# A change to a kernel

A Trainium2 kernel in Tile for eight cores. Each change is traced through the code before it is run; then its result is given, and at the end why.

## The inputs

From the reference program:

~~~python
D_MODEL = 2048
BATCH = 1
SEQ = 512
DEPTH = 2
NORM_EPS = 1e-6
BLOCK = 128
LRU_WIDTH = 1024
LRU_BLOCKS = 8
LRU_BLOCK_DIM = LRU_WIDTH // LRU_BLOCKS
CONV_WIDTH = 4
LRU_C = 8.0
SWA_Q_HEADS = 16
SWA_KV_HEADS = 2
SWA_HEAD_DIM = 64
SWA_GROUP = SWA_Q_HEADS // SWA_KV_HEADS
SWA_WIDTH = SWA_Q_HEADS * SWA_HEAD_DIM
SWA_KV_WIDTH = SWA_KV_HEADS * SWA_HEAD_DIM
WINDOW = 128
EVEN_SPLITS = [LRU_WIDTH, LRU_WIDTH, SWA_WIDTH, SWA_KV_WIDTH, SWA_KV_WIDTH, SWA_WIDTH]
EVEN_IN = sum(EVEN_SPLITS)
EVEN_MIX = LRU_WIDTH + SWA_WIDTH
MLA_HEADS = 8
MLA_Q_RANK = 768
MLA_KV_RANK = 512
MLA_NOPE = 128
MLA_ROPE = 64
MLA_V = 128
MLA_WIDTH = MLA_HEADS * MLA_V
ROPE_THETA = 10000.0
DIFF_HEADS = 8
DIFF_QK = 64
DIFF_V = 2 * DIFF_QK
DIFF_QK_WIDTH = DIFF_HEADS * 2 * DIFF_QK
DIFF_WIDTH = DIFF_HEADS * DIFF_V
DIFF_LAYER_IDX = 1
DIFF_LAMBDA_INIT = 0.8 - 0.6 * math.exp(-0.3 * DIFF_LAYER_IDX)
ODD_IN = sum(ODD_SPLITS)
ODD_MIX = MLA_WIDTH + DIFF_WIDTH
~~~

The reference program's inputs, by name, type and shape, before any split over the cores:

~~~text
x: bfloat16 [1, 512, 2048]
norm_gains: bfloat16 [2, 2048]
final_norm_gain: bfloat16 [2048]
l0_w_in: bfloat16 [2048, 4352]
l0_conv_w: bfloat16 [4, 1024]
l0_conv_b: bfloat16 [1024]
l0_gate_x_w: bfloat16 [8, 128, 128]
l0_gate_x_b: bfloat16 [8, 128]
l0_gate_a_w: bfloat16 [8, 128, 128]
l0_gate_a_b: bfloat16 [8, 128]
l0_lru_lambda: bfloat16 [1024]
l0_sinks: bfloat16 [16]
l0_w_out: bfloat16 [2048, 2048]
l1_w_in: bfloat16 [2048, 6464]
l1_q_norm: bfloat16 [768]
l1_w_uq: bfloat16 [768, 1536]
l1_kv_norm: bfloat16 [512]
l1_w_ukv: bfloat16 [512, 2048]
l1_lambda_q1: bfloat16 [64]
l1_lambda_k1: bfloat16 [64]
l1_lambda_q2: bfloat16 [64]
l1_lambda_k2: bfloat16 [64]
l1_subln: bfloat16 [128]
l1_w_out: bfloat16 [2048, 2048]
~~~

## The kernel

This version passes the check below. Parts that the changes do not touch are left out, as marked.

~~~python
import math
import ml_dtypes
import numpy as np
import concourse.bass as bass
from concourse import mybir
from concourse.replica_groups import get_cc_xor_peer_info
AL = mybir.AluOpType
AF = mybir.ActivationFunctionType
AX = mybir.AxisListType
BF = mybir.dt.bfloat16
F16 = mybir.dt.float16
F32 = mybir.dt.float32
I32 = mybir.dt.int32
ALLC = ("core_a", "core_b", "hbm")
LAMBDA_INIT = 0.8 - 0.6 * math.exp(-0.3)
NEG = -1e9
def input_shard_spec():
    return {
        "final_norm_gain": (ALLC,),
        "l0_conv_w": (None, ALLC),
        "l0_conv_b": (ALLC,),
        "l0_gate_x_w": (ALLC, None, None),
# ... lines 23 to 63 left out
def kernel(tc, ins, outs):
# ... lines 65 to 74 left out
    with tc.sbuf_pool(name="sb", bufs=1) as sb, tc.psum_pool(name="ps", bufs=1) as ps:
        def TB(shape, dt, name):
            return sb.tile(shape, dt, name=name)
        p0c = tc.sbuf_pool(name="p0", bufs=1)
        p0 = p0c.__enter__()
        def T0(shape, dt, name):
            return p0.tile(shape, dt, name=name)
        def PA(name, dt=F32):
            return ps.tile([128, 512], dt, name=name, tag="A", bufs=4)
        def PS(name, dt=F32):
            return ps.tile([128, 512 if dt == F32 else 1024], dt, name=name, tag="S", bufs=2)
        def PT(name, dt=F32):
            return ps.tile([128, 512 if dt == F32 else 1024], dt, name=name, tag="T", bufs=2)
# ... lines 88 to 102 left out
        def ldx(j):
            nc.sync.dma_start(xn[:, :, 256 * j:256 * j + 256], x_d[:, :, 256 * j:256 * j + 256])
# ... lines 105 to 119 left out
        wga = TB([128, 128], BF, "wga")
        nc.gpsimd.dma_start(wgx[:], ins["l0_gate_x_w"][0])
        nc.gpsimd.dma_start(wga[:], ins["l0_gate_a_w"][0])
        rows = TB([1, 1024], BF, "rows")
        nc.gpsimd.dma_start(rows[0:1, 160:162], ins["l0_sinks"][None, :])
        wlg = T0([128, 16, 128], BF, "wlg")
        nc.sync.dma_start(wlg[:], w0[:, :, bass.ds(pid * 128 + 1024, 128)])
        wsg = T0([128, 16, 128], BF, "wsg")
        nc.sync.dma_start(wsg[:], w0[:, :, bass.ds(pid * 128 + 3328, 128)])
        nc.sync.dma_start(rows[0:1, 0:96], ins["l1_q_norm"][None, :])
        nc.sync.dma_start(rows[0:1, 96:160], ins["l1_kv_norm"][None, :])
        nc.sync.dma_start(rows[0:1, 256:512], ins["final_norm_gain"][None, :])
        for i, n in enumerate(("l1_lambda_q1", "l1_lambda_k1", "l1_lambda_q2", "l1_lambda_k2")):
            nc.sync.dma_start(rows[0:1, 512 + 64 * i:576 + 64 * i], ins[n][None, :])
        xo = T0([128, 4, 256], BF, "xo")
        nc.sync.dma_start(xo[:], x_d[:, :, bass.ds(pid * 256, 256)])
        g1r = TB([2, 128], BF, "g1r")
        nc.sync.dma_start(g1r[:], ins["norm_gains"][1].rearrange("(r c) -> r c", c=128)[bass.ds(pid * 2, 2), :])
        wo0 = T0([128, 16, 256], BF, "wo0")
        nc.sync.dma_start(wo0[:], ins["l0_w_out"][:].rearrange("(k p) c -> p k c", p=128))
        wlat = TB([128, 16, 168], BF, "wlat")
        nc.sync.dma_start(wlat[:, :, 0:96], w1[:, :, bass.ds(pid * 96, 96)])
        nc.sync.dma_start(wlat[:, :, 96:160], w1[:, :, bass.ds(pid * 64 + 768, 64)])
        nc.sync.dma_start(wlat[:, :, 160:168], w1[:, :, bass.ds(pid * 8 + 1280, 8)])
        wl1 = {n: sb.tile([128, 16, 128], BF, name="w_" + n) for n in ("dq", "dk", "dv", "mg", "dg")}
        wl1_off = {"dq": 2368, "dk": 3392, "dv": 4416, "mg": 1344, "dg": 5440}
        wuq = TB([128, 6, 256], BF, "wuq")
        wukv = TB([128, 4, 256], BF, "wukv")
        wo1 = TB([128, 16, 256], BF, "wo1")
        sel = TB([96, 258], F16, "sel")
        def gated(dst, src, after):
            if after is not None:
                idx = tuple([slice(0, 1)] + [0] * (len(dst.shape) - 2) + [slice(0, 1)])
                nc.gpsimd.tensor_copy(dst[idx], after)
            nc.sync.dma_start(dst, src)
        def load_w1(n, after):
            gated(wl1[n][:], w1[:, :, bass.ds(pid * 128 + wl1_off[n], 128)], after)
        load_w1("dq", None)
        load_w1("dk", None)
        ya_all = TB([128, 8, 512], F16, "ya_all")
        yb_all = TB([128, 8, 512], F16, "yb_all")
# ... lines 161 to 166 left out
        yd_all = ya_all
        rcv = [hxf[t // 2][:, 2064 * (t % 2):2064 * (t % 2) + 2064].bitcast(F32).rearrange("p (r f) -> p r f", r=8) for t in range(4)]
        for h in hxf:
            nc.gpsimd.memset(h[:, 4096:4128], 0.0)
        identh = TB([128, 128], F16, "identh")
        onesf = TB([128, 128], F32, "onesf")
        onesb = TB([128, 128], BF, "onesb")
        mhalf = TB([128, 4], F32, "mhalf")
        p1_box = []
        def rsq(v, n, name, scale):
            vv = sb.tile([128, n], F32, name=name + "_v")
            nc.vector.tensor_scalar(vv[:], v, scale, 1e-6, op0=AL.mult, op1=AL.add)
            y = sb.tile([128, n], F32, name=name + "_y")
            nc.gpsimd.tensor_tensor(y[:], vv[:], mhalf[:, 0:n], op=AL.pow)
            return y
        def bcast_cols(col, name):
            hl = sb.tile([128, 2, 4], BF, name=name + "_hl")
            nc.gpsimd.tensor_copy(hl[:, 0, :], col)
            nc.gpsimd.tensor_tensor(hl[:, 1, :], col, hl[:, 0, :], op=AL.subtract)
            p = PT(name + "_p")
            for t in range(4):
                for e in range(2):
                    nc.tensor.matmul(p[:, 128 * t:128 * t + 128], lhsT=hl[:, e, t:t + 1].to_broadcast([128, 128]), rhs=identb, start=(e == 0), stop=(e == 1))
            r = (p1_box[0] if p1_box else sb).tile([128, 512], F32, name=name)
            nc.scalar.copy(r[:], p[:])
            return r
        with tc.manual_schedule(engines={mybir.EngineType.PE, mybir.EngineType.Pool}), tc.collective(
            replica_groups=groups,
            shared_outs=[t[:] for t in (ya_all, yb_all, hxf[0], hxf[1], ssq_all, gq, gkv, g3)],
            sems=20,
        ) as cc:
            sems = iter(cc.sems)
            def allgather(dst, src, pattern, **sizes):
                s = next(sems)
                inc = cc.remote_dma_broadcast_einops(dst, src, remote_sem=s, repeat=pattern, sizes=sizes or None)
                cc.wait_inc(s, inc, acquire=[dst])
            queue = []
            def push(cost, fn):
                queue.append((cost, fn))
            def fill(n):
                while queue and (n > 0 or queue[0][0] == 0):
                    c, fn = queue.pop(0)
                    fn()
                    n -= c
            def drain():
                fill(10 ** 6)
            def mm_t(dst, w, kt, rhs, st, sp):
                nc.tensor.matmul(dst[:], lhsT=w[:, kt, :], rhs=rhs, start=st, stop=sp)
            epsc = TB([128, 1], F32, "epsc")
            nc.vector.memset(epsc[:], 1e-6)
            nc.gpsimd.memset(mhalf[:], -0.5)
            nc.vector.memset(onesf[:], 1.0)
# ... lines 219 to 229 left out
            sp4 = TB([128, 2], F32, "sp4")
            nc.scalar.activation(sp4[:, 0:1], lamc[:], AF.Softplus, scale=-1.0)
            nc.scalar.activation(sqj[:, 0:1], sp4[:, 0:1], AF.Sqrt)
            nc.vector.tensor_scalar(sp4[:, 1:2], sp4[:, 0:1], -4.0, None, op0=AL.mult)
            nc.vector.tensor_scalar(sp4[:, 0:1], sp4[:, 0:1], 4.0, None, op0=AL.mult)
# ... lines 235 to 251 left out
            def zx(kt):
                mm_t(pzx, wx, kt, hT[:, kt, :], kt == 0, kt == 15)
# ... lines 254 to 289 left out
            inv0 = TB([128, 4], F32, "inv0")
            nc.scalar.activation(inv0[:], ss0[:], AF.Sqrt, bias=epsc[:, 0:1], scale=1.0 / 2048)
            r0 = TB([128, 4], F32, "r0")
            nc.vector.reciprocal(r0[:], inv0[:])
            pzkv, pzq = PA("pzkv"), PA("pzq")
            for t in range(4):
                for k4 in range(4):
                    def f(t=t, k4=k4):
                        for kt in range(4 * k4, 4 * k4 + 4):
                            nc.tensor.matmul(pzkv[:, 128 * t:128 * t + 128], lhsT=hT[:, kt, 128 * t:128 * t + 128], rhs=wkv[:, kt, :], start=(kt == 0), stop=(kt == 15))
                    push(1, f)
            kk = T0([128, 4, 128], F16, "kk")
            def kv_out():
                zkv = pzkv[:].rearrange("p (t c) -> p t c", t=4)
                r0b = r0[:].unsqueeze(2).to_broadcast([128, 4, 64])
                nc.vector.tensor_tensor(kk[:, :, 0:64], zkv[:, :, 0:64], r0b, op=AL.mult)
                nc.vector.tensor_tensor(vz[:, :, 0, 0:64], zkv[:, :, 64:128], r0b, op=AL.mult)
                nc.gpsimd.tensor_copy(kk[:, :, 64:128], kk[:, :, 0:64])
                nc.gpsimd.tensor_copy(vz[:, :, 1, 64:128], vz[:, :, 0, 0:64])
            push(0, kv_out)
            def k_tr():
                ktp = PT("ktp", F16)
                for t in range(4):
                    nc.tensor.transpose(ktp[:, 128 * t:128 * t + 128], kk[:, t, :], identh[:])
                nc.scalar.copy(kz[0:64, 0, :], ktp[0:64, 0:512])
                nc.vector.tensor_copy(kz[64:128, 1, :], ktp[64:128, 0:512])
            fill(7)
            rb0 = bcast_cols(r0[:], "rb0")
            nc.vector.tensor_tensor(xin[:, 3:515], pzx[:], rb0[:], op=AL.mult)
            nc.scalar.activation(sqj[:, 0:1], rb0[:, 0:1], AF.Tanh)
            qT = T0([128, 512], F16, "qT")
            for kt in range(16):
                push(1, lambda kt=kt: mm_t(pzq, wq, kt, hT[:, kt, :], kt == 0, kt == 15))
                if kt == 5:
                    push(1, k_tr)
            push(0, lambda: nc.vector.scalar_tensor_tensor(qT[:], pzq[:], 0.125, rb0[:], op0=AL.mult, op1=AL.mult))
            fill(7)
            pcv = PT("pcv")
            for i in range(4):
                nc.tensor.matmul(pcv[:], lhsT=cdg[:, i, :], rhs=xin[:, i:i + 512], start=(i == 0), stop=(i == 3))
            xc = T0([128, 512], F16, "xc")
            nc.scalar.activation(xc[:], pcv[:], AF.Identity, bias=prc[:, 20:21])
            fill(5)
            pgi, pgr = PA("pgi"), PA("pgr")
            nc.tensor.matmul(pgr[:], lhsT=wga[:], rhs=xc[:], start=True, stop=True)
            nc.tensor.matmul(pgi[:], lhsT=wgx[:], rhs=xc[:], start=True, stop=True)
            ti = T0([128, 512], F32, "ti")
            tr = T0([128, 512], F32, "tr")
            nc.scalar.activation(tr[:], pgr[:], AF.Tanh, bias=prc[:, 35:36], scale=0.5)
            la = T0([128, 512], F32, "la")
            lt = T0([128, 512], F32, "lt")
            nc.scalar.activation(la[:], tr[:], AF.Exp, bias=sp4[:, 1:2], scale=sp4[:, 1:2])
            nc.scalar.activation(lt[:], tr[:], AF.Tanh, bias=sp4[:, 0:1], scale=sp4[:, 0:1])
            nc.scalar.activation(ti[:], pgi[:], AF.Tanh, bias=prc[:, 34:35], scale=0.5)
            a2 = T0([128, 512], F32, "a2")
            nc.gpsimd.tensor_tensor(a2[:], la[:], la[:], op=AL.mult)
            nc.vector.scalar_tensor_tensor(a2[:], a2[:], 1.0, lt[:], op0=AL.add, op1=AL.mult)
            nc.scalar.activation(a2[:], a2[:], AF.Sqrt, scale=0.25)
            uu = T0([128, 512], F32, "uu")
            nc.vector.scalar_tensor_tensor(uu[:], ti[:], 1.0, xc[:], op0=AL.add, op1=AL.mult)
            nc.vector.tensor_tensor(uu[:], uu[:], a2[:], op=AL.mult)
            hh = T0([128, 512], F32, "hh")
            nc.vector.tensor_tensor_scan(hh[:], la[:], uu[:], 0.0, op0=AL.mult, op1=AL.add)
            drain()
            pzl, pzs = PA("pzl"), PA("pzs")
            gl, tl = T0([128, 512], F32, "gl"), T0([128, 512], F32, "tl")
            ya = T0([128, 512], F16, "ya")
            for kt in range(16):
                push(1, lambda kt=kt: mm_t(pzl, wlg, kt, hT[:, kt, :], kt == 0, kt == 15))
            def ya_out():
                nc.vector.tensor_tensor(gl[:], pzl[:], rb0[:], op=AL.mult)
                nc.scalar.activation(tl[:], gl[:], AF.Tanh, scale=0.5)
                nc.vector.scalar_tensor_tensor(gl[:], tl[:], 1.0, gl[:], op0=AL.add, op1=AL.mult)
                nc.vector.scalar_tensor_tensor(ya[:], hh[:], 0.5, gl[:], op0=AL.mult, op1=AL.mult)
                allgather(ya_all[:], ya[:], "R p f -> S p R f")
            push(0, ya_out)
            for kt in range(16):
                push(1, lambda kt=kt: mm_t(pzs, wsg, kt, hT[:, kt, :], kt == 0, kt == 15))
            gs, ts_ = lt, tr
            def gs_out():
                nc.vector.tensor_tensor(gs[:], pzs[:], rb0[:], op=AL.mult)
                nc.scalar.activation(ts_[:], gs[:], AF.Tanh, scale=0.5)
                nc.vector.scalar_tensor_tensor(gs[:], ts_[:], 1.0, gs[:], op0=AL.add, op1=AL.mult)
            push(0, gs_out)
            pw = T0([128, 4, 2, 256], F16, "pw")
            pwT = T0([128, 4, 4, 128], F16, "pwT")
# ... lines 376 to 395 left out
            def swa_tr(n):
                tpp = PT("tpp", F16)
                lo = 0 if n else 128
                for h in range(2):
                    for b in range(lo // 128, 2):
                        nc.tensor.transpose(tpp[:, 256 * h + 128 * b:256 * h + 128 * b + 128], pw[:, n, h, 128 * b:128 * b + 128], identh[:])
                if n:
                    nc.scalar.copy(pwT[:, n, :, :].rearrange("p a b -> p (a b)"), tpp[:, 0:512])
                else:
                    for h in range(2):
                        nc.vector.tensor_copy(pwT[:, n, 2 * h + 1, :], tpp[:, 256 * h + 128:256 * h + 256])
            def swa_pv(n):
                todo = [(h, b) for h in range(2) for b in range(0 if n else 1, 2)]
                for i, (h, b) in enumerate(todo):
                    nc.tensor.matmul(po[:, 128 * n:128 * n + 128], lhsT=vz[:, n - 1 + b, h, :], rhs=pwT[:, n, 2 * h + b, :], start=(i == 0), stop=(i == len(todo) - 1))
            px = {}
            def px_res(m):
                px[m] = PA("px%d" % m)
                for t in range(4):
                    nc.tensor.matmul(px[m][:, 128 * t:128 * t + 128], lhsT=xo[:, t, 128 * m:128 * m + 128], rhs=identb, start=(t == 0), stop=False)
            def px_a(m, r):
                nc.tensor.matmul(px[m][:], lhsT=wo0[:, r, 128 * m:128 * m + 128], rhs=ya_all[:, r, :], start=False, stop=False)
# ... lines 418 to 467 left out
            for m in range(2):
                for r in range(8):
                    nc.tensor.matmul(px[m][:], lhsT=wo0[:, 8 + r, 128 * m:128 * m + 128], rhs=yb_all[:, r, :], start=False, stop=(r == 7))
                nc.vector.scalar_tensor_tensor(h1[:, m, :], px[m][:], prc[:, 32 + m:33 + m], rb0[:], op0=AL.mult, op1=AL.mult)
                nc.scalar.activation(sq1[:, m, :], px[m][:], AF.Square)
                allgather(hx[m], h1[:, m, :], "R p f -> S p R f")
# ... lines 474 to 478 left out
            allgather(ssq_all[:], sqr[:], "R p f -> S (R p) f")
            load_w1("dg", h1[0:1, 1, 0:1])
            dkz = TB([128, 2, 512], F16, "dkz")
            nc.gpsimd.memset(dkz[:], 0.0)
# ... lines 483 to 486 left out
            def T1(shape, dt, name):
                return p1.tile(shape, dt, name=name)
# ... lines 489 to 493 left out
            def latd(t):
                return plat[t // 2][:, 168 * (t % 2):168 * (t % 2) + 168]
            def nat(m, r, dst, w, n, per):
                for t in range(4):
                    nc.tensor.matmul(dst(t), lhsT=hx[m][:, r, 128 * t:128 * t + 128], rhs=w[:, 2 * r + m, :n],
                                     start=(m == 0 and r == 0 and t % per == 0), stop=(m == 1 and r == 7 and t % per == per - 1))
            def tra(m, r, dst, w):
                mm_t(dst, w, 2 * r + m, hx[m][:, r, :], m == 0 and r == 0, m == 1 and r == 7)
            def lat_m(m):
                for r in range(8):
                    nat(m, r, latd, wlat, 168, 2)
            def dv_m(m, r):
                if m == 0 and r == 0:
                    pdv["p"] = PA("pdv")
                nat(m, r, lambda t: pdv["p"][:, 128 * t:128 * t + 128], wl1["dv"], 128, 4)
            sc_m = 192.0 ** -0.5
            lat_m(0)
            for r in range(8):
                tra(0, r, pdq, wl1["dq"])
            for r in range(8):
                tra(0, r, pdk, wl1["dk"])
            ps1 = PT("ps1")
            for t in range(4):
                nc.tensor.matmul(ps1[:, t:t + 1], lhsT=ssq_all[:, 128 * t:128 * t + 128], rhs=onesf[0:8, 0:1], start=True, stop=True)
            r1 = rsq(ps1[:, 0:4], 4, "nr1", 1.0 / 2048)
            r1s, r1h = T1([128, 4], F32, "r1s"), T1([128, 4], F32, "r1h")
            nc.gpsimd.tensor_tensor(r1s[:], r1[:], inv0[:], op=AL.mult)
            nc.gpsimd.tensor_scalar(r1h[:], r1s[:], 0.5, None, op0=AL.mult)
            lat_m(1)
            for r in range(4):
                tra(1, r, pdq, wl1["dq"])
            rb1 = bcast_cols(r1s[:], "rb1")
            for r in range(4, 8):
                tra(1, r, pdq, wl1["dq"])
            gated(wuq[:, :, 0:192], ins["l1_w_uq"][:].rearrange("(p t) c -> p t c", t=6), r1s[0:1, 1:2])
            gated(wukv[:], ins["l1_w_ukv"][:].rearrange("(p t) c -> p t c", t=4), r1s[0:1, 2:3])
            gated(csq[:], csq_d[:], r1s[0:1, 0:1])
            gated(tk[:], tk_d[:], r1s[0:1, 1:2])
            gated(sel[:], sel_d[:], r1s[0:1, 2:3])
            nc.gpsimd.tensor_copy(wuq[:, :, 192:224], wuq[:, :, 160:192])
            nc.gpsimd.tensor_copy(wuq[:, :, 224:256], wuq[:, :, 128:160])
            lath = T1([128, 4, 172], F16, "lath")
            lss = T1([128, 4, 2], F32, "lss")
            lsj = T1([128, 96], BF, "lsj")
            for t in range(4):
                nc.vector.scalar_tensor_tensor(lath[:, t, 0:160], latd(t)[:, 0:160], r1s[:, t:t + 1], gbc[:, 0:160], op0=AL.mult, op1=AL.mult)
            for t in range(4):
                nc.scalar.activation(lsj[:, 0:96], latd(t)[:, 0:96], AF.Square, scale=r1s[:, t:t + 1], accum_out=lss[:, t, 0:1])
                nc.scalar.activation(lsj[:, 0:64], latd(t)[:, 96:160], AF.Square, scale=r1s[:, t:t + 1], accum_out=lss[:, t, 1:2])
            for i in range(2):
                nc.vector.tensor_tensor(lath[:, 2 * i:2 * i + 2, 160:168], plat[i][:, 0:336].rearrange("p (t c) -> p t c", t=2)[:, :, 160:168],
                                        r1s[:, 2 * i:2 * i + 2].unsqueeze(2).to_broadcast([128, 2, 8]), op=AL.mult)
            lh = lath[:, :, 168:172].rearrange("p t (a b) -> p t a b", b=2)
            nc.vector.tensor_copy(lh[:, :, :, 0], lss[:])
# ... lines 548 to 557 left out
            for r in range(4, 8):
                tra(1, r, pdk, wl1["dk"])
            nc.vector.scalar_tensor_tensor(dqT[:], pdq[:], 0.125, rb1[:], op0=AL.mult, op1=AL.mult)
            for c in range(2):
                hs = slice(64 * c, 64 * c + 64)
                nc.vector.tensor_tensor(dkz[hs, c, :], pdk[hs, :], rb1[hs, :], op=AL.mult)
            dv = T1([128, 4, 128], F16, "dv")
            for m in range(2):
                for r in range(8):
                    push(1, lambda m=m, r=r: dv_m(m, r))
            push(0, lambda: nc.vector.tensor_tensor(dv[:], pdv["p"][:].rearrange("p (t c) -> p t c", t=4), r1s[:].unsqueeze(2).to_broadcast([128, 4, 128]), op=AL.mult))
            def lat_b():
                tplb = PT("tplb", F16)
                for t in range(4):
                    nc.tensor.transpose(tplb[0:76, 128 * t:128 * t + 128], lath[:, t, 96:172], identh[:])
                nc.scalar.copy(sB[:], tplb[0:76, 0:512])
                allgather(gkv[:], sB[0:64, :], "R (i t) s -> S (R i) t s", t=4)
                allgather(g3[:], sB[64:76, :], "R p s -> S (R p) s")
            pdg = PA("pdg")
            for m in range(2):
                for r in range(8):
                    push(1, lambda m=m, r=r: nat(m, r, lambda t: pdg[:, 128 * t:128 * t + 128], wl1["dg"], 128, 4))
            gd, td = T1([128, 4, 128], F32, "gd"), T1([128, 4, 128], F32, "td")
            def gd_out():
                for t in range(4):
                    nc.scalar.activation(td[:, t, :], pdg[:, 128 * t:128 * t + 128], AF.Tanh, scale=r1h[:, t:t + 1])
                nc.vector.scalar_tensor_tensor(gd[:], td[:], 1.0, pdg[:].rearrange("p (t c) -> p t c", t=4), op0=AL.add, op1=AL.mult)
            push(0, gd_out)
            pqn, pqr, pkn, pvm, pmg = {}, {}, {}, {}, {}
            qn, qr, kn, krT = (T1([128, 512], F16, n) for n in ("qn", "qr", "kn", "krT"))
            vm = T1([128, 4, 128], F16, "vm")
            rr = {}
            gm, tm = T1([128, 512], F32, "gm"), T1([128, 512], F32, "tm")
            def stats():
                psl = PT("psl")
                for t in range(4):
                    nc.tensor.matmul(psl[:, 2 * t:2 * t + 2], lhsT=g3[:, 128 * t:128 * t + 128], rhs=sel[:, 256:258], start=True, stop=True)
                lsv = T1([128, 2, 4], F32, "lsv")
                pslv = psl[:, 0:8].rearrange("p (t a) -> p t a", a=2)
                nc.vector.tensor_scalar(lsv[:, 0, :], pslv[:, :, 0], 1.0 / 768, 1e-6, op0=AL.mult, op1=AL.add)
                nc.vector.tensor_scalar(lsv[:, 1, :], pslv[:, :, 1], 1.0 / 512, 1e-6, op0=AL.mult, op1=AL.add)
                rr["rqk"] = T1([128, 8], F32, "rqk")
                nc.gpsimd.tensor_tensor(rr["rqk"][:, 4:8], lsv[:, 1, :], mhalf[:], op=AL.pow)
                nc.gpsimd.tensor_tensor(rr["rqk"][:, 0:4], lsv[:, 0, :], mhalf[:], op=AL.pow)
            def stats_b():
                rr["k"] = bcast_cols(rr["rqk"][:, 4:8], "rbk")
            krc = T1([96, 2, 512], F16, "krc")
            def kr_pre():
                nc.gpsimd.tensor_tensor(krc[:, 0, :], g3[:], tk[:, 0:512], op=AL.mult)
                nc.gpsimd.tensor_tensor(krc[:, 1, :], g3[:], tk[:, 512:1024], op=AL.mult)
            def kr():
                pkr = PT("pkr")
                nc.tensor.matmul(pkr[:], lhsT=sel[:, 0:128], rhs=krc[:, 0, :], start=True, stop=False)
                nc.tensor.matmul(pkr[:], lhsT=sel[:, 128:256], rhs=krc[:, 1, :], start=False, stop=True)
                nc.scalar.copy(krT[:], pkr[:])
            def up(box, name, w, c0, g, t, nt):
                if t == 0:
                    box["p"] = PA(name)
                nc.tensor.matmul(box["p"][:], lhsT=w[:, t, c0:c0 + 128], rhs=g[:, t, :], start=(t == 0), stop=(t == nt - 1))
            for t in range(6):
                push(1, lambda t=t: up(pqn, "pqn", wuq, 0, gq, t, 6))
            push(0, lambda: nc.scalar.mul(qn[:], pqn["p"][:], sc_m))
            for t in range(4):
                push(1, lambda t=t: up(pkn, "pkn", wukv, 0, gkv, t, 4))
            push(1, stats_b)
            push(0, lambda: nc.vector.tensor_tensor(kn[:], pkn["p"][:], rr["k"][:], op=AL.mult))
            for t in range(6):
                push(1, lambda t=t: up(pqr, "pqr", wuq, 128, gq, t, 6))
            push(0, lambda: nc.vector.scalar_tensor_tensor(qr[:], pqr["p"][:], sc_m, csq[:], op0=AL.mult, op1=AL.mult))
            push(1, kr)
            for m in range(2):
                for r in range(8):
                    def f(m=m, r=r):
                        if m == 0 and r == 0:
                            pmg["p"] = PA("pmg")
                        tra(m, r, pmg["p"], wl1["mg"])
                    push(1, f)
            def gm_out():
                nc.vector.tensor_tensor(gm[:], pmg["p"][:], rb1[:], op=AL.mult)
                nc.scalar.activation(tm[:], gm[:], AF.Tanh, scale=0.5)
                nc.vector.scalar_tensor_tensor(gm[:], tm[:], 1.0, gm[:], op0=AL.add, op1=AL.mult)
            push(0, gm_out)
            for s_ in range(4):
                def f(s_=s_):
                    if s_ == 0:
                        pvm["p"] = PA("pvm")
                    for t in range(4):
                        nc.tensor.matmul(pvm["p"][:, 128 * s_:128 * s_ + 128], lhsT=gkv[:, t, 128 * s_:128 * s_ + 128], rhs=wukv[:, t, 128:256], start=(t == 0), stop=(t == 3))
                push(1, f)
            push(0, lambda: nc.vector.tensor_tensor(vm[:], pvm["p"][:].rearrange("p (t c) -> p t c", t=4), rr["rqk"][:, 4:8].unsqueeze(2).to_broadcast([128, 4, 128]), op=AL.mult))
            pod = {}
            pd_ = T1([128, 2, 4, 512], F16, "pd_")
            std = T1([128, 4, 8], F32, "std")
            aT = T1([128, 4, 512], F16, "aT")
            od = T1([128, 4, 128], F32, "od")
            odq = T1([128, 128], F32, "odq")
            def diff_sc(i):
                n = 128 * (i + 1)
                sc2 = []
                for c in range(2):
                    sc = PS("scd")
                    sc2.append(sc)
                    nc.tensor.matmul(sc[:, 0:n], lhsT=dqT[:, 128 * i:128 * i + 128], rhs=dkz[:, c, 0:n], start=True, stop=False)
                    nc.tensor.matmul(sc[:, n - 128:n], lhsT=identb, rhs=cb[:, 256:384], start=False, stop=True)
                    nc.vector.tensor_reduce(std[:, i, c:c + 1], sc[:, 0:n], axis=AX.X, op=AL.max, negate=True)
                    nc.scalar.activation(pd_[:, c, i, 0:n], sc[:, 0:n], AF.Exp, bias=std[:, i, c:c + 1], accum_out=std[:, i, 2 + c:3 + c])
                nc.vector.reciprocal(std[:, i, 4:6], std[:, i, 2:4])
                nc.vector.scalar_tensor_tensor(std[:, i, 6:7], std[:, i, 5:6], nlam[:, 0:1], std[:, i, 2:3], op0=AL.mult, op1=AL.mult)
                nc.vector.scalar_tensor_tensor(pd_[:, 0, i, 0:n], pd_[:, 1, i, 0:n], std[:, i, 6:7], pd_[:, 0, i, 0:n], op0=AL.mult, op1=AL.add)
            def diff_tr(i):
                n = 128 * (i + 1)
                tpd = PT("tpd", F16)
                for b in range(i + 1):
                    nc.tensor.transpose(tpd[:, 128 * b:128 * b + 128], pd_[:, 0, i, 128 * b:128 * b + 128], identh[:])
                nc.scalar.copy(aT[:, i, 0:n], tpd[:, 0:n])
            def diff_pv(i):
                if not pod:
                    pod["p"] = PA("pod")
                for b in range(i + 1):
                    nc.tensor.matmul(pod["p"][:, 128 * i:128 * i + 128], lhsT=aT[:, i, 128 * b:128 * b + 128], rhs=dv[:, b, :], start=(b == 0), stop=(b == i))
                nc.vector.tensor_scalar(od[:, i, :], pod["p"][:, 128 * i:128 * i + 128], std[:, i, 4:5], None, op0=AL.mult)
                nc.scalar.activation(odq[:], od[:, i, :], AF.Square, scale=128.0 ** -0.5, accum_out=std[:, i, 7:8])
                nc.gpsimd.tensor_scalar(std[:, i, 7:8], std[:, i, 7:8], 1e-6, None, op0=AL.add)
                nc.gpsimd.tensor_tensor(rd[:, i:i + 1], std[:, i, 7:8], mhalf[:, 0:1], op=AL.pow)
                nc.gpsimd.tensor_tensor(rd[:, i:i + 1], rd[:, i:i + 1], r1s[:, i:i + 1], op=AL.mult)
            rd = T1([128, 4], F32, "rd")
            ydn = T1([128, 4, 128], F16, "ydn")
            yd = [T1([128, 128], F16, "yd%d" % t) for t in range(4)]
            yd_t = yd_all[:].rearrange("p r f -> p (r f)").rearrange("p (t r f) -> p t r f", t=4, r=8)
            def ydn_out(i):
                nc.vector.scalar_tensor_tensor(ydn[:, i, :], od[:, i, :], rd[:, i:i + 1], gd[:, i, :], op0=AL.mult, op1=AL.mult)
            def yd_out(i):
                tpy = PT("tpy", F16)
                nc.tensor.transpose(tpy[:, 0:128], ydn[:, i, :], identh[:])
                nc.scalar.activation(yd[i][:], tpy[:, 0:128], AF.Copy, scale=subl[:, 0:1])
                allgather(yd_t[:, i], yd[i][:], "R p f -> S p R f")
            pm = T1([128, 4, 512], F16, "pm")
            pmT = T1([128, 4, 512], F16, "pmT")
            stm = T1([128, 4, 4], F32, "stm")
            yc = [T1([128, 128], F16, "yc%d" % t) for t in range(4)]
            yc_t = yb_all[:].rearrange("p r f -> p (r f)").rearrange("p (t r f) -> p t r f", t=4, r=8)
            pf = {}
            def mla_sc(i):
                n = 128 * (i + 1)
                q0 = slice(128 * i, 128 * i + 128)
                sc = PS("scm")
                nc.tensor.matmul(sc[:, 0:n], lhsT=qn[:, q0], rhs=kn[:, 0:n], start=True, stop=False)
                nc.tensor.matmul(sc[:, 0:n], lhsT=qr[:, q0], rhs=krT[:, 0:n], start=False, stop=False)
                nc.tensor.matmul(sc[:, n - 128:n], lhsT=identb, rhs=cb[:, 256:384], start=False, stop=True)
                nc.vector.tensor_reduce(stm[:, i, 0:1], sc[:, 0:n], axis=AX.X, op=AL.max, negate=True)
                nc.vector.tensor_tensor(stm[:, i, 0:1], stm[:, i, 0:1], rr["rqk"][:, i:i + 1], op=AL.mult)
                nc.scalar.activation(pm[:, i, 0:n], sc[:, 0:n], AF.Exp, bias=stm[:, i, 0:1], scale=rr["rqk"][:, i:i + 1], accum_out=stm[:, i, 1:2])
                nc.vector.reciprocal(stm[:, i, 1:2], stm[:, i, 1:2])
                nc.vector.tensor_scalar(pm[:, i, 0:n], pm[:, i, 0:n], stm[:, i, 1:2], None, op0=AL.mult)
            def mla_tr(i):
                n = 128 * (i + 1)
                tpm = PT("tpm", F16)
                for b in range(i + 1):
                    nc.tensor.transpose(tpm[:, 128 * b:128 * b + 128], pm[:, i, 128 * b:128 * b + 128], identh[:])
                nc.scalar.copy(pmT[:, i, 0:n], tpm[:, 0:n])
            def mla_pv(i):
                q0 = slice(128 * i, 128 * i + 128)
                poc = PT("poc")
                for b in range(i + 1):
                    nc.tensor.matmul(poc[:, 0:128], lhsT=vm[:, b, :], rhs=pmT[:, i, 128 * b:128 * b + 128], start=(b == 0), stop=(b == i))
                nc.vector.scalar_tensor_tensor(yc[i][:], poc[:, 0:128], 0.5, gm[:, q0], op0=AL.mult, op1=AL.mult)
                allgather(yc_t[:, i], yc[i][:], "R p f -> S p R f")
            def pf_d(t, r4):
                tt = slice(128 * t, 128 * t + 128)
                if r4 == 0:
                    pf[t] = PA("pf%d" % t)
                    for m in range(2):
                        nc.tensor.matmul(pf[t][:, 128 * m:128 * m + 128], lhsT=x1b[:, m, tt], rhs=identb, start=(m == 0), stop=False)
                for r in range(4 * r4, 4 * r4 + 4):
                    nc.tensor.matmul(pf[t][:, 0:256], lhsT=yd_t[:, t, r, :], rhs=wo1[:, 8 + r, :], start=False, stop=False)
            out_d = out[0].rearrange("(t p) d -> t p d", p=128)
            snd = [rcv[t][:, 0, :] for t in range(4)]
            def gather_to_rank0(t):
                s = next(sems)
                for arm in tc.SwitchCoreId([mybir.EngineType.Pool], n=128):
                    rank = arm.logical % 8
                    if rank:
                        peer = get_cc_xor_peer_info(arm.logical, rank)
                        cc.remote_dma(rcv[t][:, rank, :], snd[t], remote_sem=s, pid=peer.peer_pid,
                                      routing_id=peer.peer_routing_id, dma_engine_mask=peer.peer_dma_mask)
                    else:
                        total = 0
                        for r in range(1, 8):
                            total += get_cc_xor_peer_info(arm.logical + r, r).peer_dma_mask.bit_count()
                        cc.wait_inc(s, total, acquire=[rcv[t]])
            fsq = T1([128, 256], F32, "fsq")
            fst = T1([128, 4], F32, "fst")
            def fin(t):
                for r in range(8):
                    nc.tensor.matmul(pf[t][:, 0:256], lhsT=yc_t[:, t, r, :], rhs=wo1[:, r, :], start=False, stop=(r == 7))
                nc.vector.tensor_tensor(snd[t][:, 0:128].bitcast(BF), pf[t][:, 0:256], gbc[:, 256:512], op=AL.mult)
                nc.scalar.activation(fsq[:], pf[t][:, 0:256], AF.Square, accum_out=snd[t][:, 128:129])
                gather_to_rank0(t)
            def fin_b(t):
                nc.vector.tensor_reduce(fst[:, t:t + 1], rcv[t][:, :, 128], axis=AX.X, op=AL.add)
                rf = T1([128, 1], F32, "rf%d" % t)
                nc.scalar.activation(rf[:], fst[:, t:t + 1], AF.Sqrt, bias=epsc[:, 0:1], scale=1.0 / 2048)
                nc.vector.reciprocal(rf[:], rf[:])
                ob = p1.tile([128, 8, 256], BF, name="ob%d" % t)
                nc.vector.tensor_scalar(ob[:], rcv[t][:, :, 0:128].bitcast(BF), rf[:, 0:1], None, op0=AL.mult)
                nc.sync.dma_start(out_d[t], ob[:].rearrange("p r c -> p (r c)"))
            fill(3)
            lat_b()
            fill(2)
            diff_sc(3)
            fill(6)
            diff_sc(2)
            load_w1("mg", pd_[0:1, 0, 2, 0:1])
            gated(wo1[:], ins["l1_w_out"][:].rearrange("(k p) c -> p k c", p=128), pd_[0:1, 1, 2, 0:1])
            fill(6)
            diff_tr(3)
            stats()
            kr_pre()
            fill(5)
            diff_pv(3)
            diff_sc(1)
            fill(5)
            diff_tr(2)
            fill(5)
            diff_pv(2)
            diff_sc(0)
            fill(4)
            diff_tr(1)
            fill(4)
            ydn_out(3)
            diff_pv(1)
            diff_tr(0)
            fill(2)
            yd_out(3)
            fill(2)
            ydn_out(2)
            diff_pv(0)
            fill(4)
            yd_out(2)
            ydn_out(1)
            fill(4)
            ydn_out(0)
            mla_sc(3)
            mla_sc(2)
            fill(4)
            yd_out(1)
            fill(4)
            yd_out(0)
            fill(4)
            mla_tr(3)
            mla_sc(1)
            fill(4)
            mla_tr(2)
            mla_sc(0)
            drain()
            nc.scalar.activation(fsq[:, 0:1], stm[:, 0, 1:2], AF.Sqrt)
            pf_d(3, 0)
            pf_d(3, 1)
            mla_tr(1)
            mla_pv(3)
            pf_d(2, 0)
            mla_pv(2)
            mla_tr(0)
            mla_pv(1)
            pf_d(2, 1)
            mla_pv(0)
            pf_d(1, 0)
            pf_d(1, 1)
            with tc.manual_schedule(engines={mybir.EngineType.PE, mybir.EngineType.Pool, mybir.EngineType.DVE, mybir.EngineType.Activation}):
                fin(3)
                fin(2)
                pf_d(0, 0)
                pf_d(0, 1)
                fin(1)
                fin_b(3)
                fin(0)
                fin_b(2)
                fin_b(1)
                fin_b(0)
            p1c.__exit__(None, None, None)
~~~

## The check

Each version is built for the chip and then run in the instruction-level simulator with its race detector on. The run must end, and the outputs must be finite and agree with the reference within bounds. A version can fail by a data race, a semaphore race, a deadlock, NaN or inf, wrong values, a read of memory that it has not written, or a refusal by the build. The simulator fills memory that was never written with NaN and refuses most reads of bytes that still belong to an earlier tile. Tile gives a tile its slot at its first write; tiles of one tag take their slots in the order in which the code first writes them, while other ready work may be reordered; a deadlock over slots is found when the kernel is built.

## Change 1, to the kernel above

~~~diff
--- before.py
+++ after.py
@@ -179,10 +179,12 @@
             y = sb.tile([128, n], F32, name=name + "_y")
             nc.gpsimd.tensor_tensor(y[:], vv[:], mhalf[:, 0:n], op=AL.pow)
             return y
-        def bcast_cols(col, name):
+        def split_cols(col, name):
             hl = sb.tile([128, 2, 4], BF, name=name + "_hl")
             nc.gpsimd.tensor_copy(hl[:, 0, :], col)
             nc.gpsimd.tensor_tensor(hl[:, 1, :], col, hl[:, 0, :], op=AL.subtract)
+            return hl
+        def bcast_cols(hl, name):
             p = PT(name + "_p")
             for t in range(4):
                 for e in range(2):
@@ -314,7 +316,7 @@
                 nc.scalar.copy(kz[0:64, 0, :], ktp[0:64, 0:512])
                 nc.vector.tensor_copy(kz[64:128, 1, :], ktp[64:128, 0:512])
             fill(7)
-            rb0 = bcast_cols(r0[:], "rb0")
+            rb0 = bcast_cols(split_cols(r0[:], "rb0"), "rb0")
             nc.vector.tensor_tensor(xin[:, 3:515], pzx[:], rb0[:], op=AL.mult)
             nc.scalar.activation(sqj[:, 0:1], rb0[:, 0:1], AF.Tanh)
             qT = T0([128, 512], F16, "qT")
@@ -518,11 +520,12 @@
             r1 = rsq(ps1[:, 0:4], 4, "nr1", 1.0 / 2048)
             r1s, r1h = T1([128, 4], F32, "r1s"), T1([128, 4], F32, "r1h")
             nc.gpsimd.tensor_tensor(r1s[:], r1[:], inv0[:], op=AL.mult)
+            hl1 = split_cols(r1s[:], "rb1")
             nc.gpsimd.tensor_scalar(r1h[:], r1s[:], 0.5, None, op0=AL.mult)
             lat_m(1)
             for r in range(4):
                 tra(1, r, pdq, wl1["dq"])
-            rb1 = bcast_cols(r1s[:], "rb1")
+            rb1 = bcast_cols(hl1, "rb1")
             for r in range(4, 8):
                 tra(1, r, pdq, wl1["dq"])
             gated(wuq[:, :, 0:192], ins["l1_w_uq"][:].rearrange("(p t) c -> p t c", t=6), r1s[0:1, 1:2])
@@ -598,9 +601,10 @@
                 nc.vector.tensor_scalar(lsv[:, 1, :], pslv[:, :, 1], 1.0 / 512, 1e-6, op0=AL.mult, op1=AL.add)
                 rr["rqk"] = T1([128, 8], F32, "rqk")
                 nc.gpsimd.tensor_tensor(rr["rqk"][:, 4:8], lsv[:, 1, :], mhalf[:], op=AL.pow)
+                rr["hlk"] = split_cols(rr["rqk"][:, 4:8], "rbk")
                 nc.gpsimd.tensor_tensor(rr["rqk"][:, 0:4], lsv[:, 0, :], mhalf[:], op=AL.pow)
             def stats_b():
-                rr["k"] = bcast_cols(rr["rqk"][:, 4:8], "rbk")
+                rr["k"] = bcast_cols(rr["hlk"], "rbk")
             krc = T1([96, 2, 512], F16, "krc")
             def kr_pre():
                 nc.gpsimd.tensor_tensor(krc[:, 0, :], g3[:], tk[:, 0:512], op=AL.mult)
@@ -632,11 +636,12 @@
                             pmg["p"] = PA("pmg")
                         tra(m, r, pmg["p"], wl1["mg"])
                     push(1, f)
-            def gm_out():
+            def gm_a():
                 nc.vector.tensor_tensor(gm[:], pmg["p"][:], rb1[:], op=AL.mult)
                 nc.scalar.activation(tm[:], gm[:], AF.Tanh, scale=0.5)
+            def gm_b():
                 nc.vector.scalar_tensor_tensor(gm[:], tm[:], 1.0, gm[:], op0=AL.add, op1=AL.mult)
-            push(0, gm_out)
+            push(0, gm_a)
             for s_ in range(4):
                 def f(s_=s_):
                     if s_ == 0:
@@ -661,6 +666,8 @@
                     nc.tensor.matmul(sc[:, n - 128:n], lhsT=identb, rhs=cb[:, 256:384], start=False, stop=True)
                     nc.vector.tensor_reduce(std[:, i, c:c + 1], sc[:, 0:n], axis=AX.X, op=AL.max, negate=True)
                     nc.scalar.activation(pd_[:, c, i, 0:n], sc[:, 0:n], AF.Exp, bias=std[:, i, c:c + 1], accum_out=std[:, i, 2 + c:3 + c])
+            def diff_mx(i):
+                n = 128 * (i + 1)
                 nc.vector.reciprocal(std[:, i, 4:6], std[:, i, 2:4])
                 nc.vector.scalar_tensor_tensor(std[:, i, 6:7], std[:, i, 5:6], nlam[:, 0:1], std[:, i, 2:3], op0=AL.mult, op1=AL.mult)
                 nc.vector.scalar_tensor_tensor(pd_[:, 0, i, 0:n], pd_[:, 1, i, 0:n], std[:, i, 6:7], pd_[:, 0, i, 0:n], op0=AL.mult, op1=AL.add)
@@ -707,6 +714,8 @@
                 nc.vector.tensor_reduce(stm[:, i, 0:1], sc[:, 0:n], axis=AX.X, op=AL.max, negate=True)
                 nc.vector.tensor_tensor(stm[:, i, 0:1], stm[:, i, 0:1], rr["rqk"][:, i:i + 1], op=AL.mult)
                 nc.scalar.activation(pm[:, i, 0:n], sc[:, 0:n], AF.Exp, bias=stm[:, i, 0:1], scale=rr["rqk"][:, i:i + 1], accum_out=stm[:, i, 1:2])
+            def mla_mx(i):
+                n = 128 * (i + 1)
                 nc.vector.reciprocal(stm[:, i, 1:2], stm[:, i, 1:2])
                 nc.vector.tensor_scalar(pm[:, i, 0:n], pm[:, i, 0:n], stm[:, i, 1:2], None, op0=AL.mult)
             def mla_tr(i):
@@ -753,77 +762,86 @@
                 nc.vector.tensor_tensor(snd[t][:, 0:128].bitcast(BF), pf[t][:, 0:256], gbc[:, 256:512], op=AL.mult)
                 nc.scalar.activation(fsq[:], pf[t][:, 0:256], AF.Square, accum_out=snd[t][:, 128:129])
                 gather_to_rank0(t)
+            rf = [T1([128, 1], F32, "rf%d" % t) for t in range(4)]
             def fin_b(t):
                 nc.vector.tensor_reduce(fst[:, t:t + 1], rcv[t][:, :, 128], axis=AX.X, op=AL.add)
-                rf = T1([128, 1], F32, "rf%d" % t)
-                nc.scalar.activation(rf[:], fst[:, t:t + 1], AF.Sqrt, bias=epsc[:, 0:1], scale=1.0 / 2048)
-                nc.vector.reciprocal(rf[:], rf[:])
+                nc.scalar.activation(rf[t][:], fst[:, t:t + 1], AF.Sqrt, bias=epsc[:, 0:1], scale=1.0 / 2048)
+            def fin_c(t):
+                nc.vector.reciprocal(rf[t][:], rf[t][:])
                 ob = p1.tile([128, 8, 256], BF, name="ob%d" % t)
-                nc.vector.tensor_scalar(ob[:], rcv[t][:, :, 0:128].bitcast(BF), rf[:, 0:1], None, op0=AL.mult)
+                nc.vector.tensor_scalar(ob[:], rcv[t][:, :, 0:128].bitcast(BF), rf[t][:, 0:1], None, op0=AL.mult)
                 nc.sync.dma_start(out_d[t], ob[:].rearrange("p r c -> p (r c)"))
-            fill(3)
-            lat_b()
-            fill(2)
-            diff_sc(3)
-            fill(6)
-            diff_sc(2)
-            load_w1("mg", pd_[0:1, 0, 2, 0:1])
-            gated(wo1[:], ins["l1_w_out"][:].rearrange("(k p) c -> p k c", p=128), pd_[0:1, 1, 2, 0:1])
-            fill(6)
-            diff_tr(3)
-            stats()
-            kr_pre()
-            fill(5)
-            diff_pv(3)
-            diff_sc(1)
-            fill(5)
-            diff_tr(2)
-            fill(5)
-            diff_pv(2)
-            diff_sc(0)
-            fill(4)
-            diff_tr(1)
-            fill(4)
-            ydn_out(3)
-            diff_pv(1)
-            diff_tr(0)
-            fill(2)
-            yd_out(3)
-            fill(2)
-            ydn_out(2)
-            diff_pv(0)
-            fill(4)
-            yd_out(2)
-            ydn_out(1)
-            fill(4)
-            ydn_out(0)
-            mla_sc(3)
-            mla_sc(2)
-            fill(4)
-            yd_out(1)
-            fill(4)
-            yd_out(0)
-            fill(4)
-            mla_tr(3)
-            mla_sc(1)
-            fill(4)
-            mla_tr(2)
-            mla_sc(0)
-            drain()
-            nc.scalar.activation(fsq[:, 0:1], stm[:, 0, 1:2], AF.Sqrt)
-            pf_d(3, 0)
-            pf_d(3, 1)
-            mla_tr(1)
-            mla_pv(3)
-            pf_d(2, 0)
-            mla_pv(2)
-            mla_tr(0)
-            mla_pv(1)
-            pf_d(2, 1)
-            mla_pv(0)
-            pf_d(1, 0)
-            pf_d(1, 1)
             with tc.manual_schedule(engines={mybir.EngineType.PE, mybir.EngineType.Pool, mybir.EngineType.DVE, mybir.EngineType.Activation}):
+                fill(3)
+                lat_b()
+                fill(2)
+                diff_sc(3)
+                fill(6)
+                diff_sc(2)
+                diff_mx(3)
+                load_w1("mg", pd_[0:1, 0, 3, 0:1])
+                gated(wo1[:], ins["l1_w_out"][:].rearrange("(k p) c -> p k c", p=128), pd_[0:1, 0, 3, 0:1])
+                fill(6)
+                diff_tr(3)
+                stats()
+                kr_pre()
+                diff_mx(2)
+                fill(4)
+                diff_pv(3)
+                diff_sc(1)
+                fill(4)
+                diff_tr(2)
+                diff_mx(1)
+                fill(4)
+                diff_pv(2)
+                diff_sc(0)
+                fill(4)
+                diff_tr(1)
+                diff_mx(0)
+                fill(4)
+                diff_pv(1)
+                ydn_out(3)
+                diff_tr(0)
+                fill(3)
+                yd_out(3)
+                ydn_out(2)
+                diff_pv(0)
+                fill(4)
+                yd_out(2)
+                fill(4)
+                ydn_out(1)
+                mla_sc(3)
+                mla_sc(2)
+                ydn_out(0)
+                fill(4)
+                yd_out(1)
+                mla_mx(3)
+                fill(4)
+                yd_out(0)
+                mla_mx(2)
+                fill(3)
+                mla_tr(3)
+                mla_sc(1)
+                fill(4)
+                mla_tr(2)
+                mla_sc(0)
+                mla_mx(1)
+                drain()
+                gm_b()
+                mla_mx(0)
+                nc.scalar.activation(fsq[:, 0:1], stm[:, 0, 1:2], AF.Sqrt)
+                pf_d(3, 0)
+                mla_tr(1)
+                pf_d(3, 1)
+                mla_pv(3)
+                mla_tr(0)
+                mla_pv(2)
+                pf_d(2, 0)
+                mla_pv(1)
+                mla_pv(0)
+                pf_d(2, 1)
+                pf_d(1, 0)
+                pf_d(1, 1)
                 fin(3)
                 fin(2)
                 pf_d(0, 0)
@@ -831,7 +849,11 @@
                 fin(1)
                 fin_b(3)
                 fin(0)
+                fin_c(3)
                 fin_b(2)
+                fin_c(2)
                 fin_b(1)
+                fin_c(1)
                 fin_b(0)
+                fin_c(0)
             p1c.__exit__(None, None, None)
~~~

### Trace

1. The hunks, in order.
- `split_cols`/`bcast_cols`: the bf16 high/low split (`hl`, SBUF) becomes its own function; the PT tile (tag "T") stays in `bcast_cols`.
- `rb0`: the same two calls, nested.
- `hl1 = split_cols(r1s[:], "rb1")`: moved ahead of `lat_m(1)`.
- `stats`/`stats_b`: the split of `rqk[:, 4:8]` moves into `stats`, kept in `rr["hlk"]`.
- `gm_out` becomes `gm_a` (queued) and `gm_b` (called after `drain()`).
- `diff_sc` loses its tail to `diff_mx`; `mla_sc` loses its tail to `mla_mx`.
- `fin_b` splits into `fin_b` and `fin_c`; `rf` becomes a list of four [128, 1] tiles.
- The call list moves under a manual schedule of PE, Pool, DVE and Activation, with new fill counts, new gate sources for "mg" and `wo1`, and a new order of the `pf_d`, `mla_tr` and `mla_pv` calls.

2. The split. `hl[:, 0, :]` is written by `nc.gpsimd.tensor_copy`, then `hl[:, 1, :]` from `col` and `hl[:, 0, :]`. All operands are SBUF, as GpSimd needs. For `hl1`, `r1s` is written on the line before. For `rr["hlk"]`, the `pow` into `rqk[:, 4:8]` is the line before. Does `stats_b` find the key? `stats()` is called after 3+2+6+6 = 17 units of fill, and `stats_b` lies deeper in the queue (step 4), so the key exists. Columns 0:4 of `rqk` are written later in the same `stats` call, on Pool. Closed.

3. The tails. Is each `_mx` called between its `_sc` and its `_tr`?
- diff: sc(3), sc(2), mx(3), tr(3), mx(2), then sc(1), tr(2), mx(1), sc(0), tr(1), mx(0), tr(0). Each tr follows its mx.
- mla: sc(3), sc(2), mx(3), mx(2), tr(3), sc(1), tr(2), sc(0), mx(1), drain, mx(0), tr(1), tr(0). Also right.
The gate source `pd_[0:1, 0, 3, 0:1]` is written by Exp in `diff_sc(3)` and again in `diff_mx(3)`, both before the gate. `std[:, i, 4:5]` is read by `diff_pv(i)`, always after mx(i). These orders hold.

4. The queue and its costs. With the call list now in fixed order, which queued work has been issued at each call? The pushes, all printed, have these running totals:
- `dv_m`: 16; then the copy to `dv` at cost 0.
- `nat` for "dg": 32; then `gd_out`.
- `pqn`: 6, so 38; then `qn`.
- `pkn`: 4, so 42; `stats_b`: 43; then `kn`.
- `pqr`: 6, so 49; then `qr` at cost 0.
- `kr`: 50, which writes `krT`.
- `pmg`: 66; then `gm_a`. `pvm`: 70; then `vm`.
`fill(n)` runs `while queue and (n > 0 or queue[0][0] == 0)`, subtracting `c`, so each call takes exactly n units here plus any zero-cost items next in line.

5. The old fills up to `mla_sc(3)`: 3, 2, 6, 6 make 17; 5, 5, 5 make 32; 4, 4 make 40; 2, 2 make 44; 4, 4 make 52. The call came after 52 units, past `kr` at 50, with two units to spare.

6. The new fills, in order:
- 3 → 3; 2 → 5; 6 → 11; 6 → 17, then diff_tr(3), `stats`, `kr_pre`.
- 4 → 21, `diff_pv(3)`: `dv` was complete at 16.
- 4 → 25, `diff_tr(2)`; 4 → 29, `diff_pv(2)`.
- 4 → 33, `diff_tr(1)`: `gd_out` ran at 32.
- 4 → 37, `diff_pv(1)`, `ydn_out(3)`: `gd` is there.
- 3 → 40, `yd_out(3)`, `ydn_out(2)`, `diff_pv(0)`.
- 4 → 44, `yd_out(2)`; 4 → 48, `ydn_out(1)`, then `mla_sc(3)`.
Thus `mla_sc(3)` is called at 48, not 50 or more. The last queued item run is `up(pqr, ..., 4, 6)`: units 44 to 48 are t = 0 to 4 of `pqr`.

7. What does `mla_sc(3)` read at 48? `nc.tensor.matmul(sc[:, 0:n], lhsT=qn[:, q0], rhs=kn[:, 0:n]...)`: `qn` at 38 and `kn` at 43 are written. Next, `lhsT=qr[:, q0], rhs=krT[:, 0:n]` with q0 = 384:512, n = 512. `qr` is written only by the zero-cost item behind unit 49, and `krT` only by `nc.scalar.copy(krT[:], pkr[:])` in `kr`, unit 50. Both are still in the queue. `mla_sc(2)` and `ydn_out(0)` come before the next `fill(4)`, so `mla_sc(2)` reads them too.

8. Could something else have issued `kr` or the `qr` write? Between the first push of `dv_m` and `fill(3)` every line is printed, and none calls `fill` or `drain`. No function called in the list up to `mla_sc(3)` calls `fill`. If older items were left in the queue, they would use up units first and move `kr` further back. The count therefore cannot reach 50.

9. Could a scheduler cure it? Dependencies follow traced order: a read traced before the write cannot depend on that write; the later write is ordered after the read instead. PE was already in manual order and stays so. `qr` and `krT` are T1 tiles first written by these late items, and a tile gets its slot at its first write, so at the read these tiles have neither data nor an assigned slot of their own.

10. The remaining places, briefly.
- Tag "A", 4 buffers: `pod` is first written at 21 while `pdg` lives to 32; `pqn`, `pkn` and `pqr` follow with their readers. At the end `pf[3]`, `pf[2]`, `pf[1]` and `pf[0]` need four, after `pod`, `pmg` and `pvm` are finished. No overflow shows.
- Tag "T", 2 buffers: the late order tpm(1), poc(3), tpm(0), poc(2) has each evacuation issued right after its PE writes, so no circular wait appears.
- `gm_b` follows `drain()`, which runs `gm_a`, and precedes every `mla_pv`.
- `fin_b(t)` writes `rf[t]` before `fin_c(t)` takes its reciprocal; bytes and names match.
- The semaphore iterator is used the same number of times in the call list: two in `lat_b`, four `yd_out`, four `mla_pv`, four `gather_to_rank0`.

11. Weighing. The read of `qr` and `krT` in `mla_sc(3)` precedes any write in traced order on every schedule, and nothing else found fails earlier. Its form could be a build stop over a tile that has no slot yet, or NaN from unwritten bytes, but the cause is a read of memory not yet written. The forecast is a failure as an unwritten read.

Verdict before the run: it reads memory that it has not written, or goes out of bounds (chance of passing: 3 in 100).

### Result

The version read memory that it had not written, or went out of bounds.

~~~text
concourse.bass_interp.WorkerFailure: Worker process crashed during simulation: 1 (exit code 1), 2 (exit code 1), 3 (exit code 1), 4 (exit code 1), 5 (exit code 1), 6 (exit code 1), 7 (exit code 1), 8 (exit code 1)
Worker 1 raised RuntimeError: Attempt to read data for sbuf tensor qr_917 (id: 106) accessed memory that's potentially conflicting with
- wx_113 (line 81, id: 10)
(The other workers' errors are in this exception's `raised`, and on stderr.)
~~~

## Trying a fix

Steps 6 and 7 found this. `qr_917` is the unwritten `qr` that `mla_sc(3)` reads at unit 48, over old `wx_113` bytes. Two more units must precede the call; raising the fill after `yd_out(2)` supplies them, covering `krT` and `mla_sc(2)` too.

~~~diff
--- before.py
+++ after.py
@@ -809,5 +809,5 @@
                 fill(4)
                 yd_out(2)
-                fill(4)
+                fill(6)
                 ydn_out(1)
                 mla_sc(3)
~~~

`fill(6)` carries the count from 44 to 50: the last `pqr` matmul, the free write of `qr`, then `kr` with its copy to `krT`. Later fills reach 65, and `drain()` still finishes `pmg` and `pvm`. `pkr` is evacuated at once and no new tag "A" tile opens early. What remains is a fault hidden behind this one, such as a remote race; none shows in the printed lines. Chance of passing: 88 in 100.

The patched version passed the check.

The run confirms that two more units suffice: the check passes, with exactly 50 issued before `mla_sc(3)`, so no unit is spare. It does not test the rest of the change hunk by hunk, and the patched version was not run on a chip. The patch cures the fault and keeps the change; it gives up having `mla_sc(3)` issued ahead of the last `pqr` matmul and `kr`, and moves the later queued work two units earlier up to `drain()`. By the printed fills no other consumer is called before the queued item that it needs.

## Why change 1 failed

A consumer called outside the queue is covered only if the fills before it reach the queued item that writes each operand coming from the queue; by the printed `fill` and `push`, nothing else issues that item. The old list protected `mla_sc(3)` with 52 units, two to spare. The new counts spent that margin and two units more. On a chip the matmul would take other bytes as `qr` and `krT`, since the code issues it before their writes; the scores would be wrong (not run).

The trace in hindsight. The forecast was right. Steps 6 and 7 decided it, and step 5's count of the old fills stands when recounted. Step 8 closed the doubt about left-out lines: leftover queue items could only delay `kr`.

The result settles step 11's open form: the build finished, and the simulator refused the read of `qr`, rather than a build stop or NaN. It fits step 9's remark that the tile did not yet own its slot. Step 7's `krT` read is the same fault, though the printed message names only `qr`; in the patched version both are written by unit 50.

To carry over. When fill counts over a queue of pushed work are retuned, or the calls between them reordered, sum the units before each consumer and compare with the position of each queued item that writes one of its operands, zero-cost items included.
